# A change to a kernel

A Trainium2 kernel in raw Bass. Each change is traced through the code before it is run; then its result is given, and at the end why.

## The inputs

From the reference program:

~~~python
D_MODEL = 1024
BATCH = 1
SEQ = 512
DEPTH = 2
HEAD_DIM = 64
FOX_HEADS = 6
DIFF_HEADS = 4
DIFF_QK_DIM = 32
DIFF_V_DIM = 64
DSA_HEADS = 6
DSA_KV_DIM = 64
IDX_HEADS = 4
IDX_DIM = 64
DSA_TOPK = 256
ROPE_THETA = 500000.0
ROPE_FRACTION = 4
Q_BLOCK = 128
NORM_EPS = 1e-6
FFN_HIDDEN = -(-8 * D_MODEL // (3 * 256)) * 256
MIX_WIDTH = FOX_HEADS * HEAD_DIM + DIFF_HEADS * DIFF_V_DIM + DSA_HEADS * HEAD_DIM
SPLIT_SIZES = (
    FOX_HEADS * HEAD_DIM,
    FOX_HEADS * HEAD_DIM,
    FOX_HEADS * HEAD_DIM,
    FOX_HEADS,
    DIFF_HEADS * 2 * DIFF_QK_DIM,
    DIFF_HEADS * 2 * DIFF_QK_DIM,
    DIFF_HEADS * DIFF_V_DIM,
    DSA_HEADS * HEAD_DIM,
    DSA_KV_DIM,
    DSA_KV_DIM,
    IDX_HEADS * IDX_DIM,
    IDX_DIM,
    IDX_HEADS,
)
IN_WIDTH = sum(SPLIT_SIZES)
GRID_W = 64
CTX_LEN = 256
ROPE_THETA_2 = 10000.0
A_HEADS = 8
A_KV_HEADS = 2
A_WINDOW = 128
A_BLOCK = 128
B_HEADS = 8
B_Q_LORA = 384
B_KV_LORA = 256
B_NOPE = 64
B_ROPE = 32
B_V = 64
B_BLOCK = 128
def setup_inputs(seed=0):
    out = dict(first_inputs(seed))
    for name, value in second_inputs(seed + 1).items():
        if name != "x":
            out[name + "_2"] = value
    return out
def setup_inputs(seed=0):
    import zlib
    import numpy as np
    out = dict(_drawn_inputs(seed))
    spreads = {}
    factors = {'attn_norm': 4.018,
     'fox_qn': 8.0,
     'fox_kn': 8.0,
     'diff_qn': 8.0,
     'diff_kn': 8.0,
     'diff_lk1': 4.837,
     'diff_lq2': 2.741,
     'diff_subln': 8.0,
     'dsa_qn': 8.0,
     'dsa_kn': 8.0,
     'ffn_norm': 4.813,
     'ctx_2': 3.185,
     'ada_b_2': 8.0,
     'norm_g_2': 8.0,
     'a_sink_2': 8.0,
     'b_q_norm_g_2': 8.0,
     'b_w_uq_2': 5.306,
     'b_kv_norm_g_2': 8.0,
     'c_rpb_2': 8.0}
    for name, (base, spread) in spreads.items():
        noise = np.random.default_rng([zlib.crc32(name.encode()), seed]).standard_normal(out[name].shape)
        drawn = base * np.exp(spread * noise) if base else spread * noise
        out[name] = __import__('jax').numpy.asarray(drawn.astype(out[name].dtype))
    for name, factor in factors.items():
        out[name] = (out[name] * factor).astype(out[name].dtype)
    return out
~~~

## The kernel

This version passes the check below. Parts that the changes do not touch are left out, as marked.

~~~python
from contextlib import ExitStack
import numpy as np
import concourse.bass as bass
from concourse import mybir
F32 = mybir.dt.float32
F32R = mybir.dt.float32r
ALU = mybir.AluOpType
ACT = mybir.ActivationFunctionType
AX = mybir.AxisListType
ds = bass.ds
P = 128
DM = 1024
KD = DM // P
S = 512
CTX = 256
DEPTH = 2
# ... lines 17 to 97 left out
class Base(dict):
    def add(self, counts, times=1):
        for k, v in counts.items():
            self[k] = self[k] + v * times
    def at(self, counts, i):
        b = Base(self)
        for k, v in counts.items():
            b[k] = self[k] + i * v
        return b
class Chain:
    def __init__(self, sem):
        self.sem, self.n = sem, 1
    def step(self, ins):
        self.n = self.n + 1
        return ins.then_inc(self.sem, 1)
    def wait(self, e):
        if self.n != 1:
            e.wait_ge(self.sem, self.n)
def build_program(nc, I, consts, out):
    ctx = ExitStack()
    with ctx:
        BASE, END = 16512, 229344
        off = [BASE]
        def at(name, shape, dt, offset):
            size = int(np.prod(shape[1:])) * 4
            assert offset + size <= END, (name, offset + size)
            return nc.alloc_sbuf_tensor_at(name, shape, dt, offset=offset)
# ... lines 125 to 132 left out
        cols = fixed("cols", [P, 127])
        rows_l = fixed("rows_l", [P, ROW_W])
        cond = fixed("cond", [P, KD, 2])
        mod = fixed("mod", [P, DEPTH, 24, 2])
        ones = fixed("ones", [P, P])
# ... lines 138 to 152 left out
        R = X0 + KD * S * 4
        xc_t = at("xc_t", [P, KD, CTX], F32, R)
        R2 = R + KD * CTX * 4
        h1_hi = at("h1_hi", [P, KD, S], F32R, R)
        h1_lo = at("h1_lo", [P, KD, S], F32R, R + 16384)
        proj = at("proj", [P, NT, IN_W], F32, R + 32768)
        PJ_END = R + 32768 + 44192
        squares = at("squares", [P, NT, 512], F32, PJ_END + 38432)
        o_all1 = at("o_all1", [P, KD, S], F32, R)
        idx_t = at("idx_t", [P, 2 * 384 + 512], F32, PJ_END + 4096)
        o1_hi = at("o1_hi", [P, KD, S], F32R, R + 32768)
# ... lines 164 to 169 stand in the diff
        rope_tmp = at("rope_tmp", [P, 4, 256], F32, PJ_END)
        small = at("small", [P, 920], F32, PJ_END + 12288)
# ... lines 172 to 185 left out
        o1_early_hi = at("o1_early_hi", [P, 3, S], F32R, R + 18432)
        o1_early_lo = at("o1_early_lo", [P, 3, S], F32R, R)
        fold_part = at("fold_part", [P, S], F32, R + 16384)
# ... lines 189 to 276 left out
        vecs = at("vecs", [127, P], F32, R + 19000 - 19000 % 32)
        pad_rows = at("pad_rows", [CH, 16, 128], F32, PJ_END + 24576)
        ps = ctx.enter_context(nc.psum_tensor("ps", [P, 8, 512], F32))
# ... lines 280 to 285 stand in the diff
        sems = {}
        def semaphore(name):
            sems[name] = ctx.enter_context(nc.semaphore(name))
            return sems[name]
        class Signals:
            pass
        sig = Signals()
        sig.x_loaded = semaphore("x_loaded")
        sig.x_half0 = semaphore("x_half0")
        sig.x_half1 = semaphore("x_half1")
        sig.consts = semaphore("consts")
        sig.pad_done = semaphore("pad_done")
        sig.pad_store = semaphore("pad_store")
        sig.out_stored = semaphore("out_stored")
        sig.out_scaled = semaphore("out_scaled")
        sig.w_high_done = semaphore("w_high_done")
        sig.w_low_done = semaphore("w_low_done")
        sig.w_used = semaphore("w_used")
        sig.bank_done = semaphore("bank_done")
        sig.evac_act = semaphore("evac_act")
        sig.evac_vec = semaphore("evac_vec")
        sig.sq_ready = semaphore("sq_ready")
        sig.sq_added = semaphore("sq_added")
        sig.ctx_copied = semaphore("ctx_copied")
        sig.gate_scaled = semaphore("gate_scaled")
        sig.silu_scaled = semaphore("silu_scaled")
        sig.sum_step = semaphore("sum_step")
        sig.root_ready = semaphore("root_ready")
        sig.inv_ready = semaphore("inv_ready")
        sig.full_ready = semaphore("full_ready")
        sig.part_high = semaphore("part_high")
        sig.part_low = semaphore("part_low")
        sig.ctx_part = semaphore("ctx_part")
        sig.staged_ready = semaphore("staged_ready")
        sig.qk_bank = semaphore("qk_bank")
        sig.qk_ready = semaphore("qk_ready")
        sig.scores_ready = semaphore("scores_ready")
        sig.max_ready = semaphore("max_ready")
        sig.probs_ready = semaphore("probs_ready")
        sig.probs_turned = semaphore("probs_turned")
        sig.turned_ready = semaphore("turned_ready")
        sig.turned_second = semaphore("turned_second")
        sig.sum_inverse = semaphore("sum_inverse")
        sig.o_ready = semaphore("o_ready")
        sig.o_done = semaphore("o_done")
        sig.eps_ready = semaphore("eps_ready")
        sig.parts_squared = semaphore("parts_squared")
        sig.parts_summed = semaphore("parts_summed")
        sig.parts_rooted = semaphore("parts_rooted")
        sig.parts_ready = semaphore("parts_ready")
        sig.gate_signed = semaphore("gate_signed")
        sig.gate_logs = semaphore("gate_logs")
        sig.gate_ready = semaphore("gate_ready")
        sig.gates_summed = semaphore("gates_summed")
        sig.gate_copied = semaphore("gate_copied")
        sig.gate_low = semaphore("gate_low")
        sig.idx_rotated = semaphore("idx_rotated")
        sig.z_store0 = semaphore("z_store0")
        sig.z_store1 = semaphore("z_store1")
        sig.z_load0 = semaphore("z_load0")
        sig.silu_ready = semaphore("silu_ready")
        sig.prod_ready = semaphore("prod_ready")
        sig.bias_load0 = semaphore("bias_load0")
        sig.bias_load1 = semaphore("bias_load1")
        sig.bias_raw0 = semaphore("bias_raw0")
        sig.bias_raw1 = semaphore("bias_raw1")
        sig.bias_masked = semaphore("bias_masked")
        sig.bias_stored = semaphore("bias_stored")
        sig.pool_prep = semaphore("pool_prep")
        sig.mod_ready = semaphore("mod_ready")
        sig.side_landed = semaphore("side_landed")
        sig.ada_landed0 = semaphore("ada_landed0")
        sig.ada_landed1 = semaphore("ada_landed1")
        sig.ada_half = semaphore("ada_half")
# ... lines 360 to 365 stand in the diff
        sig.gate_stored = semaphore("gate_stored")
        sig.gate_landed = semaphore("gate_landed")
        sig.x_copied = semaphore("x_copied")
        sig.idx_staged = semaphore("idx_staged")
        sig.idx_turned = semaphore("idx_turned")
        sig.idx_copied = semaphore("idx_copied")
        sig.idx_scores = semaphore("idx_scores")
        sig.idx_relu = semaphore("idx_relu")
        sig.idx_used = semaphore("idx_used")
        sig.combined = semaphore("combined")
        sig.inverse_wide = semaphore("inverse_wide")
        sig.qk_high = semaphore("qk_high")
        sig.wide_ready = semaphore("wide_ready")
        sig.o_scaled = semaphore("o_scaled")
        sig.fold_ready = semaphore("fold_ready")
        sig.fold_taken = semaphore("fold_taken")
        sig.pair_squared = semaphore("pair_squared")
        sig.pair_summed = semaphore("pair_summed")
        sig.pair_rooted = semaphore("pair_rooted")
        sig.pair_inverse = semaphore("pair_inverse")
        sig.pair_wide = semaphore("pair_wide")
        sig.pair_done = semaphore("pair_done")
        sig.keep_ready = semaphore("keep_ready")
        sig.half_scored = semaphore("half_scored")
        sig.sink_ready = semaphore("sink_ready")
        sig.sink_exp = semaphore("sink_exp")
        sig.rope_staged = semaphore("rope_staged")
        sig.keys_staged = semaphore("keys_staged")
        sig.pair_staged = semaphore("pair_staged")
        names = list(sems)
        landed = [ctx.enter_context(nc.semaphore(f"w_landed{i}")) for i in range(2)]
        vec_chain, act_chain, pool_chain, pe_chain, sp_chain = (
            ctx.enter_context(nc.semaphore(n)) for n in ("vec_steps", "act_steps", "pool_steps", "pe_steps", "sp_steps"))
        stands_alone = ctx.enter_context(nc.semaphore("stands_alone"))
        def alone(e):
            e.sem_inc(stands_alone, 1)
# ... lines 402 to 417 left out
        def gate_piece(e, B, j, row, rows_landed):
# ... lines 419 to 421 left out
            e.tensor_tensor(w, w, row[:].unsqueeze(1).to_broadcast([P, 2, DM]), ALU.mult).then_inc(sig.w_gated, 1)
# ... lines 423 to 427 left out
        def claim(e, bank):
            if bank in bank_free:
                name, value = bank_free[bank]
                e.wait_ge(sems[name], value)
# ... lines 432 to 452 left out
        class Product(Stage):
# ... lines 454 to 489 left out
            def columns(self, i):
                return self.width
# ... lines 492 to 530 left out
            def tensor(self, e, B, L, ch):
# ... lines 532 to 534 left out
                for b, i, odd in self.each(B):
                    k0, width = self.k_at, self.columns(i)
                    for j, nk in enumerate(self.kts):
# ... lines 538 to 541 left out
                        for (n, m, t0, nt), kk in self.spots(i, nk):
                            k, bank = k0 + kk, self.bank(i, n)
                            cols = slice(m * P, (m + 1) * P)
# ... lines 545 to 551 left out
                            if self.mode == "tok":
                                mm = three(e, ps[:, bank, 0:width], wh[:, kk, :], wl[:, kk, :],
                                           self.hi[:, k, cols], self.lo[:, k, cols], "h", st, sp)
                            else:
                                mm = three(e, ps[:, bank, 0:nt], wh[:, kk, cols], wl[:, kk, cols],
# ... lines 557 to 566 left out
                                self.beside(e, b, L, i, j, n)
                        k0 += nk
        class Modulation:
# ... lines 570 to 575 stand in the diff
                    src = by_k(I["ada_w_2"], 4 * half, 4, slice(512 * g, 512 * g + 512), L)
                    e.dma_start(ada_w[:, 4 * half:4 * half + 4, :], src).then_inc(sems[f"ada_landed{half}"], 16)
            def multiply(self, e, B, g, half, ch):
                e.wait_ge(sems[f"ada_landed{half}"], B[f"ada_landed{half}"] + 16 * (g + 1))
                if g >= 2 and half == 0:
                    e.wait_ge(sig.ada_done, B["ada_done"] + g - 1)
                for k in range(4 * half, 4 * half + 4):
                    ch.wait(e)
                    for v in range(2):
                        acc, w, c = ada_acc[:, 2 * (g % 2) + v, :], ada_w[:, k, :], cond[:, k, v:v + 1]
                        if k == 0:
                            ins = e.tensor_scalar(acc, w, c, None, ALU.mult)
                        else:
                            ins = e.scalar_tensor_tensor(out=acc, in0=w, scalar=c, in1=acc, op0=ALU.mult, op1=ALU.add)
                        if k % 4 == 3 and v == 1:
                            ins.then_inc(sig.ada_added if half else sig.ada_half, 1)
                        else:
                            ch.step(ins)
                if half == 0:
                    e.wait_ge(sig.ada_half, B["ada_half"] + g + 1)
# ... lines 596 to 614 stand in the diff
            def view(self, c=None, heads=None):
                c, heads = (self.c, self.heads) if c is None else (c, heads)
                return proj[:, :, c:c + heads * self.width].rearrange("p t (h w) -> p t h w", h=heads)
            def table(self, base):
                return small[:, base:base + 140].rearrange("p (t g) -> p t g", t=NT)[:, :, self.at:self.at + self.heads]
        class InProduct(Product):
# ... lines 621 to 627 left out
            def __init__(self, hi, lo, norm):
# ... lines 629 to 631 left out
                self.counts.update({"sum_step": 1, "root_ready": 1, "inv_ready": 1, "side_landed": 16 * 4,
                                    "parts_squared": n, "parts_summed": n, "parts_rooted": n, "parts_ready": n,
# ... lines 634 to 636 left out
            def columns(self, i):
                return sum(b - a for a, b in IN_GROUPS[i][1])
# ... lines 639 to 711 left out
            def square(self, e, B, p):
# ... lines 713 to 717 left out
                e.activation(squares[:, :, 0:n], proj[:, :, x.c:x.c + n], ACT.Square).then_inc(sig.parts_squared, 1)
            def root(self, e, B, p):
                x = self.parts[p]
                e.wait_ge(sig.parts_summed, B["parts_summed"] + p + 1)
                e.activation(x.table(140), x.table(0), ACT.Sqrt, scale=1.0 / x.width, bias=eps_col[:, 0:1]).then_inc(sig.parts_rooted, 1)
            def gate_logs(self, e, B, ch):
# ... lines 724 to 726 left out
                ch.wait(e)
                e.activation(small[:, 492:516], small[:, 468:492], ACT.Ln, bias=ones[:, 0:1]).then_inc(sig.gate_logs, 1)
            def gate_copy(self, e, B):
                e.wait_ge(sig.gates_summed, B["gates_summed"] + 1)
                e.activation(gate_t[:], ps[0:70, 7, :], ACT.Copy, scale=-1.0).then_inc(sig.gate_copied, 1)
# ... lines 732 to 735 left out
            def relu_index(self, e, B, n):
                w = (self.rounds[n][0] + 1) * P
                e.wait_ge(sig.idx_scores, B["idx_scores"] + n + 1)
                for half in range(2):
# ... lines 740 to 742 left out
                    e.activation(relu_s[:, m % 4, 0:w], ps[:, 6 + half, 0:w], ACT.Relu, scale=HD ** -0.5).then_inc(sig.idx_relu, 1)
# ... lines 744 to 783 left out
            def prepare(self, e, B, L, ch):
# ... lines 785 to 790 left out
                ch.wait(e)
                row = self.row
                ch.step(e.tensor_tensor_reduce(small[:, 588:620], row("diff_lq1"), row("diff_lk1"), 1.0, 0.0, ALU.mult, ALU.add, lam[:, 0:1]))
                ch.wait(e)
# ... lines 795 to 797 left out
            def gate_signs(self, e, B, ch):
                zf, az, lg, mn = self.gate_fields()
                self.evacuated(e, B, 1)
                ch.wait(e)
                ch.step(e.tensor_tensor(zf, proj[:, :, FF:FF + FH], bc(self.row("fox_fb").unsqueeze(1), [P, NT, FH]), ALU.add))
                ch.wait(e)
                ch.step(e.tensor_scalar(mn, zf, 0.0, None, ALU.min))
                e.scalar_tensor_tensor(out=az, in0=zf, scalar=-1.0, in1=zf, op0=ALU.mult, op1=ALU.max).then_inc(sig.gate_signed, 1)
            def gate_sums(self, e, B, L, ch):
                zf, az, lg, mn = self.gate_fields()
                lf = small[:, 640:920].rearrange("p (t c) -> p t c", t=NT)
                e.wait_ge(sig.gate_logs, B["gate_logs"] + 1)
                ch.wait(e)
# ... lines 811 to 813 left out
                ch.wait(e)
# ... lines 815 to 822 left out
            def turn(self, e, ch, x, heads, width):
                half = width // 8
# ... lines 825 to 859 left out
            def weigh_index(self, e, B, ch, n):
                t, c = self.rounds[n]
                w, sc = (t + 1) * P, score_tile(t)
                for half in range(2):
# ... lines 864 to 869 left out
                    add = cst("causal")[:, 512 - w:512] if h == 0 else sc
# ... lines 871 to 968 left out
        class AddOut(Evac):
# ... lines 970 to 975 left out
            def vector(self, e, B, L, st, i, ch):
                follow, last = Base(B), self.follow and i == st.groups - 1
                follow.add(st.counts)
                for n, m, t0, nt in st.order():
# ... lines 980 to 982 left out
                    if self.gate is None:
                        e.tensor_tensor(x, ps[:, bank, 0:nt], x, ALU.add).then_inc(sig.evac_vec, 1)
                    else:
                        g = mod[:, self.gate, 16 + k, (0 if t0 == 0 else 1):(1 if t0 == 0 else 2)]
                        e.scalar_tensor_tensor(out=x, in0=ps[:, bank, 0:nt], scalar=g, in1=x, op0=ALU.mult, op1=ALU.add).then_inc(sig.evac_vec, 1)
# ... lines 988 to 993 left out
        class SiluOut(Evac):
# ... lines 995 to 1000 left out
            def scalar(self, e, B, L, st, i, ch):
                done = 0
                for n, m, t0, nt in st.order():
                    par = m % 2
                    if t0 == 0:
                        e.wait_ge(sems[f"z_store{par}"], B[f"z_store{par}"] + 16 * (m // 2))
# ... lines 1007 to 1010 left out
                    if t0 + nt == st.tokens:
                        e.wait_ge(sig.evac_act, B["evac_act"] + done)
                        e.dma_start(z_dram[:, self.k0 + i * 4 + m, 0:st.tokens], self.buf[:, par, 0:st.tokens]).then_inc(sems[f"z_store{par}"], 16)
        class LatentOut(Evac):
# ... lines 1015 to 1023 left out
                return {"sq_ready": st.tiles, "sq_added": n, "part_high": st.all_banks, "part_low": st.all_banks}
# ... lines 1025 to 1028 left out
            def scalar(self, e, B, L, st, i, ch):
                e.wait_ge(sig.combined, B["combined"])
                for n, m, t0, nt in st.order():
# ... lines 1032 to 1036 left out
                    if t0:
                        ins.then_inc(sig.sq_ready, 1)
                    e.activation(lat_hi[:, c, t0:t0 + nt], src, ACT.Copy, scale=self.gain(c)).then_inc(sig.part_high, 1)
            def vector(self, e, B, L, st, i, ch):
                ch.wait(e)
                for n, m, t0, nt in st.order():
                    c = self.k0 + m
                    e.wait_ge(sig.part_high, B["part_high"] + n + 1)
                    e.scalar_tensor_tensor(out=lat_lo[:, c, t0:t0 + nt], in0=ps[:, st.bank(i, n), 0:nt], scalar=self.gain(c),
                                           in1=lat_hi[:, c, t0:t0 + nt].bitcast(F32), op0=ALU.mult, op1=ALU.subtract).then_inc(sig.part_low, 1)
            def gpsimd(self, e, B, L, st, i, ch):
                n = 0
                for m in range(st.tiles):
                    c = self.k0 + m
                    if self.added(c):
                        e.wait_ge(sig.sq_ready, B["sq_ready"] + m + 1)
# ... lines 1053 to 1056 left out
                        e.tensor_tensor(total, total, self.squared(c), ALU.add).then_inc(sig.sq_added, 1)
# ... lines 1058 to 1082 left out
        class QueriesUp(Product):
# ... lines 1084 to 1098 left out
            def scalar(self, e, B, L, ch):
                for b, i, odd in self.each(B):
                    self.cuts(e, b, i, odd, cut_high)
                    if i == 0:
# ... lines 1103 to 1106 left out
                        ins.then_inc(sig.root_ready, 1)
                        e.wait_ge(sig.inv_ready, B["inv_ready"] + 1)
                    self.evac.scalar(e, b, L, self, i, ch)
            def vector(self, e, B, L, ch):
                for b, i, odd in self.each(B):
                    self.cuts(e, b, i, odd, cut_low)
                    if i == 0:
                        e.wait_ge(sig.root_ready, B["root_ready"] + 1)
# ... lines 1115 to 1129 left out
        class GateUp(Product):
            ring = 7
            late = ("bank_done", "gate_scaled", "silu_ready", "silu_scaled", "prod_ready", "part_high", "part_low", "sum_step", "root_ready", "inv_ready")
            def __init__(self, hi, lo, evac, norm):
# ... lines 1134 to 1137 left out
                self.counts.update({"sum_step": 1, "root_ready": 1, "inv_ready": 1})
                self.ada = Modulation()
                self.counts.update(self.ada.counts)
            def sync(self, e, B, L, ch):
                for b, i, odd in self.each(B):
# ... lines 1143 to 1145 left out
                    if i == 0:
                        e.wait_ge(sig.sq_ready, B["sq_ready"])
                    if 0 < i <= self.ada.GROUPS:
                        self.ada.load(e, B, L, i - 1)
            def scalar(self, e, B, L, ch):
                for b, i, odd in self.each(B):
# ... lines 1152 to 1158 stand in the diff
                        cut_low(e, b, 1, KD * 256)
                    else:
                        self.norm.invert_wide(e, b)
                    if 0 < i <= self.ada.GROUPS:
                        self.ada.multiply(e, B, i - 1, 0, ch)
                    self.evac.gates(e, b, self, i)
                    cut_low(e, b, 2, self.next_size if i == FFG - 1 else KD * 256)
                    if 0 < i <= self.ada.GROUPS:
                        self.ada.multiply(e, B, i - 1, 1, ch)
                    if 1 < i <= self.ada.GROUPS + 1:
                        self.ada.take(e, B, L, i - 2)
# ... lines 1170 to 1199 left out
        class GatedOut(Evac):
# ... lines 1201 to 1209 left out
            def scalar(self, e, B, L, st, i, ch):
# ... lines 1211 to 1213 left out
                for m in range(2):
                    e.wait_ge(sig.prod_ready, B["prod_ready"] + m + 1)
                    e.activation(act_hi[:, i * 2 + m, :], gated[:, m, :], ACT.Copy).then_inc(sig.part_high, 1)
# ... lines 1217 to 1225 left out
            def products(self, e, B, st, i):
# ... lines 1227 to 1230 left out
                for m in range(2):
                    e.wait_ge(sig.part_high, B["part_high"] + m + 1)
# ... lines 1233 to 1304 left out
        class Gained(Stage):
# ... lines 1306 to 1312 left out
            def scalar(self, e, B, L, ch):
                def square(k):
# ... lines 1315 to 1317 left out
                    e.activation(dst, x_t[:, k, :], ACT.Square).then_inc(sig.sq_ready, 1)
                for k in range(KD):
                    e.wait_ge(sig.evac_vec, B["evac_vec"] - KD + k + 1)
                    e.activation(h1_hi[:, k, :], x_t[:, k, :], ACT.Copy, scale=self.gain(k)).then_inc(sig.part_high, 1)
# ... lines 1322 to 1328 left out
            def cut_chunk(self, e, B, k):
                e.wait_ge(sig.part_high, B["part_high"] + k + 1)
# ... lines 1331 to 1334 left out
            def gpsimd(self, e, B, L, ch):
                for k in range(1, KD):
                    e.wait_ge(sig.sq_ready, B["sq_ready"] + k + 1)
                    if k > 1:
                        e.wait_ge(sig.sq_added, B["sq_added"] + k - 1)
                    e.tensor_tensor(square_sum[:], square_sum[:], self.squares_[:, k % 2, :], ALU.add).then_inc(sig.sq_added, 1)
# ... lines 1341 to 1346 left out
            def sum_wide(self, e, B):
                claim(e, 7)
                e.wait_ge(sig.sq_added, B["sq_added"])
                e.matmul(ps[:, 7, :], ones[:], square_sum[:], start=True, stop=True).then_inc(sig.sum_step, 1)
                release(7, B, ("root_ready", 1))
            def root(self, e, B, dst, src):
                e.wait_ge(sig.sum_step, B["sum_step"] + 1)
                e.activation(dst, src, ACT.Sqrt, scale=1.0 / DM, bias=eps_col[:, 0:1]).then_inc(sig.root_ready, 1)
# ... lines 1355 to 2039 left out
        VEC_AT, n = {}, 0
# ... lines 2041 to 2111 left out
                ch.step(e.tensor_copy(band_r[:, 0:P], cst("before")))
# ... lines 2113 to 2154 left out
        class CausalPairs(Stage):
# ... lines 2156 to 2302 left out
            def scalar(self, e, B, L, ch):
# ... lines 2304 to 2341 left out
                def shift(u):
                    half = 64 * (self.units[u].n % 2)
# ... lines 2344 to 2372 left out
            def vector(self, e, B, L, ch):
# ... lines 2374 to 2391 left out
                def low_part(k):
                    e.wait_ge(sig.part_high, B["part_high"] + k + 1)
# ... lines 2394 to 2420 left out
            def gpsimd(self, e, B, L, ch):
# ... lines 2422 to 2424 left out
                e.tensor_copy(keys_twice[:].rearrange("p t (c w) -> p t c w", c=2),
                              bc(key.unsqueeze(2), [P, NT, 2, 64])).then_inc(sig.keys_staged, 1)
                def add_halves(u):
                    n = self.units[u].n
                    half = slice(64 * (n % 2), 64 * (n % 2) + 64)
                    e.wait_ge(sig.staged_ready, B["staged_ready"] + u + 2)
                    e.wait_ge(sig.fold_ready, B["fold_ready"] + n + 1)
                    e.tensor_tensor(o_diff[half, n // 2, :], wide1[u % 2][half, :], fold_part[half, :], ALU.add).then_inc(sig.fold_taken, 1)
                    e.wait_ge(sig.fold_taken, B["fold_taken"] + n + 1)
                for u, x in enumerate(self.units):
# ... lines 2435 to 2452 left out
                    e.wait_ge(sig.o_done, B["o_done"] + u + 1)
                    dst = wide1[u % 2][:] if x.kind == "diff" else o_all1[:, x.chunk, :]
                    e.tensor_tensor(dst, o_raw1[u % 2][:], wide1[u % 2][:], ALU.mult).then_inc(sig.o_scaled, 1)
        class ContextIn(Stage):
# ... lines 2457 to 2462 left out
            def rows(self, e, B, ch):
# ... lines 2464 to 2466 left out
                ch.wait(e)
# ... lines 2468 to 2488 left out
        class ModNorm(Stage):
# ... lines 2490 to 2504 left out
            def cut_chunk(self, e, B, k):
                for src, nt, t0, v in self.summed if k else ():
                    e.wait_ge(sig.sq_ready, B["sq_ready"] + self.nv * k + v + 1)
# ... lines 2508 to 2510 left out
                    e.tensor_tensor(total, total, self.squared(k, t0, nt), ALU.add).then_inc(sig.sq_added, 1)
            def cut_piece(self, e, B):
                pass
            def scalar(self, e, B, L, ch):
                if not self.context:
                    e.activation(stat[:, 0:1], eps_col[:, 0:1], ACT.Sqrt)
                for k in range(KD):
                    for src, nt, t0, v in self.summed:
# ... lines 2519 to 2521 left out
                        e.activation(self.squared(k, t0, nt), src[:, k, :], ACT.Square).then_inc(sig.sq_ready, 1)
# ... lines 2523 to 2529 left out
                e.activation(mod_inv[:, 0:n], ps[:, self.sum_bank, 0:n], ACT.Sqrt, scale=1.0 / DM, bias=eps_col[:, 0:1]).then_inc(sig.root_ready, 1)
                for k in range(KD):
# ... lines 2532 to 2534 left out
                    ins.then_inc(sig.part_high, 1)
# ... lines 2536 to 2554 left out
            def vector(self, e, B, L, ch):
                e.wait_ge(sig.root_ready, B["root_ready"] + 1)
                e.reciprocal(mod_inv[:], mod_inv[:]).then_inc(sig.inv_ready, 1)
                e.wait_ge(sig.inv_ready, B["inv_ready"] + 1)
                for a, b in ((0, NT), (NT, NA)):
                    e.tensor_copy(mod_stage[:, a:b, :], bc(mod_inv[:, a:b].unsqueeze(2), [P, b - a, P])).then_inc(sig.staged_ready, 1)
# ... lines 2561 to 2576 left out
                def low(k):
                    e.wait_ge(sig.part_high, B["part_high"] + k + 1)
                    for src, nt, t0, v in self.halves:
                        ins = e.scalar_tensor_tensor(out=h2_lo[:, k, t0:t0 + nt], in0=mod_full[:, k % 2, t0:t0 + nt], scalar=self.shift(k, v),
                                                     in1=h2_hi[:, k, t0:t0 + nt].bitcast(F32), op0=ALU.add, op1=ALU.subtract)
# ... lines 2582 to 2590 left out
                    low(k)
        class ModGain(Stage):
            counts = {"mod_ready": 1}
# ... lines 2594 to 2606 stand in the diff
            aside = True
            def __init__(self, parts, tmp):
                self.parts, self.tmp = parts, tmp
            def vector(self, e, B, L, ch):
                for n, (x, h, pr, f) in enumerate(self.parts):
                    cs, sn = (bc(cst(g + f).rearrange("p (t d) -> p t d", t=NT).unsqueeze(2), [P, NT, h, pr]) for g in ("cos", "sin"))
# ... lines 2613 to 2617 left out
        def stage_keys(e, kv):
            key = qkv_a[:, :, 512 + 64 * kv:576 + 64 * kv]
            e.tensor_copy(key_stage[kv][:].rearrange("p t (c w) -> p t c w", c=2),
                          bc(key.unsqueeze(2), [P, NA, 2, 64])).then_inc(sig.keys_staged, 1)
# ... lines 2622 to 2624 left out
            def vector(self, e, B, L, ch):
                e.wait_ge(sig.combined, B["combined"])
                stage_keys(e, 0)
# ... lines 2628 to 2634 stand in the diff
        class GateIn(Stage):
            aside = joined = True
            def sync(self, e, B, L, ch):
# ... lines 2638 to 2640 left out
        class RowsProduct(WideProduct):
            PIECES = 4
            def __init__(self, src, hi, lo):
                self.src, self.hi, self.lo = src, hi, lo
                self.pieces, self.next_size, self.groups, self.first_bank = self.PIECES, 0, 1, 0
                self.paced, self.all_banks, self.first_size = KD, 2 * NT, 2 * DM
                self.counts = {"piece": self.pieces, "pair": self.pieces // 2, "w_high_done": self.pieces,
                               "w_low_done": self.pieces, "w_used": self.pieces - 1}
            def sync(self, e, B, L, ch):
# ... lines 2650 to 2656 left out
                for t in range(NT):
                    e.wait_ge(sig.x_copied, B["x_copied"] + t + 1)
                    e.wait_ge(sig.out_scaled, B["out_scaled"] + t + 1)
                    e.dma_start(out[0, t * P:(t + 1) * P, :], out_rows[:, t, :]).then_inc(sig.out_stored, 16)
                e.wait_ge(sig.out_stored, B["out_stored"] + 16 * NT)
            def half(self, t, h):
                return out_rows[:, t, 512 * h:512 * h + 512]
            def scalar(self, e, B, L, ch):
                def square(t, h):
                    e.wait_ge(sig.x_turned, B["x_turned"] + 2 * t + h + 1)
                    if t:
                        e.wait_ge(sig.sq_ready, B["sq_ready"] + 2 * t + h - 1)
                    e.activation(out_squares[:, h, :], ps[:, 2 * t + h, :], ACT.Square, accum_out=out_sum[:, 2 * t + h:2 * t + h + 1]).then_inc(sig.sq_ready, 1)
# ... lines 2670 to 2674 left out
                for t in range(NT):
                    square(t, 1)
                    e.wait_ge(sig.sq_added, B["sq_added"] + t + 1)
                    e.wait_ge(sig.sq_ready, B["sq_ready"] + 2 * t + 2)
                    e.activation(out_inv[:, t:t + 1], out_sum[:, 2 * t + 1:2 * t + 2], ACT.Sqrt, scale=1.0 / DM,
                                 bias=out_base[:, t:t + 1]).then_inc(sig.root_ready, 1)
# ... lines 2681 to 2683 left out
                    e.activation(self.half(t, 0), self.half(t, 0), ACT.Copy, scale=out_inv[:, t:t + 1]).then_inc(sig.out_scaled, 1)
            def vector(self, e, B, L, ch):
# ... lines 2686 to 2690 left out
                for t in range(NT):
                    e.wait_ge(sig.sq_ready, B["sq_ready"] + 2 * t + 1)
                    ch.step(e.tensor_tensor(self.half(t, 0), ps[:, 2 * t, :], final_row[:, 0:512], ALU.mult))
                    e.tensor_scalar(out_base[:, t:t + 1], out_sum[:, 2 * t:2 * t + 1], 1.0 / DM, EPS, ALU.mult, ALU.add).then_inc(sig.sq_added, 1)
                    e.wait_ge(sig.root_ready, B["root_ready"] + t + 1)
                    ch.wait(e)
# ... lines 2697 to 2700 left out
            def tensor(self, e, B, L, ch):
                for bank in range(2 * NT):
# ... lines 2703 to 2705 left out
                    if bank == 7:
                        e.wait_ge(sig.o_done, B["o_done"])
                    for c in range(4):
                        e.matmul(ps[:, bank, c * P:(c + 1) * P], x_t[:, 4 * h + c, t * P:(t + 1) * P], ident, start=c == 0, stop=False, is_transpose=True)
                for j in range(self.pieces):
# ... lines 2711 to 2714 left out
                    for bank in range(2 * NT):
                        t, h = bank // 2, bank % 2
                        half, tokens = slice(512 * h, 512 * h + 512), slice(t * P, (t + 1) * P)
# ... lines 2718 to 2760 left out
        def window_mla_units():
# ... lines 2762 to 2764 left out
            whole = [(t, 0, NT, None) for t in range(NT)]
# ... lines 2766 to 2869 left out
        def enter(e, B, before, but=()):
            for n in sorted({n for s in before for n, v in s.counts.items() if v and n not in STREAM + but}):
                e.wait_ge(sems[n], B[n])
        def run(e, engine, ch, barrier=True):
            for n in SIGNALS[engine]:
                e.sem_inc(sems[n], HEAD_START if n in PIPELINED else 1)
# ... lines 2876 to 2878 left out
            def play(e, B, L, stages, before):
                for s in stages:
                    f, used = METHODS[engine](s)
                    if used:
                        if barrier and before and not s.joined:
# ... lines 2884 to 2890 left out
                            ch.wait(e)
                            alone(e)
                        f(e, B, L, ch)
                    B.add(s.counts)
# ... lines 2895 to 2897 left out
            for L in range(DEPTH):
# ... lines 2899 to 2906 left out
                   "vector": method("vector", lambda s: s.vector), "tensor": method("tensor", lambda s: s.tensor),
                   "gpsimd": method("gpsimd", lambda s: s.gpsimd)}
        PIPELINED = ("qk_bank", "scores_ready", "max_ready", "probs_ready", "probs_turned", "turned_ready", "o_ready", "o_done")
# ... lines 2910 to 2916 stand in the diff
            "tensor": ["ada_done", "bank_done", "sum_step", "qk_bank", "scores_ready", "probs_turned", "o_ready", "gates_summed",
                       "x_turned", "idx_turned", "idx_scores", "inverse_wide", "pair_summed", "pair_wide", "half_scored"],
            "gpsimd": ["sq_added", "silu_scaled", "staged_ready", "bias_masked", "pool_prep", "o_scaled", "pair_squared", "pair_staged", "rope_staged", "fold_taken"],
# ... lines 2920 to 2958 left out
~~~

## The check

Each version is built for the chip and then run in the instruction-level simulator with its race detector on. The run must end, and the outputs must be finite and agree with the reference within bounds. A version can fail by a data race, a semaphore race, a deadlock, NaN or inf, wrong values, a read of memory that it has not written, or a refusal by the build. The simulator fills memory that was never written with NaN and refuses most reads of bytes that still belong to an earlier tile.

## Change 1, to the kernel above

~~~diff
--- before.py
+++ after.py
@@ -164,6 +164,7 @@
         o1_lo = at("o1_lo", [P, KD, S], F32R, R + 49152)
         ada_w = at("ada_w", [P, KD, 512], F32, R + 106496)
         ada_acc = at("ada_acc", [P, 4, 512], F32, R + 69632)
+        mod_rows = [at(f"mod_rows{i}", [P, 512], F32, R + 65536 + 2048 * i) for i in range(2)]
         relu_s = at("relu_s", [P, 4, S], F32, PJ_END + 16384)
         tri_wide = at("tri_wide", [P, S], F32, PJ_END + 16384 + 6144)
         idx_keys = at("idx_keys", [P, NT, 128], F32, PJ_END + 9216)
@@ -280,6 +281,7 @@
         flat = ps[:].rearrange("p b c -> p (b c)")
         mod_full = at("mod_full", [P, 2, ALL], F32, B1 + 18432)
         z_dram = nc.dram_tensor("z_scratch", [P, KD, ALL], F32).ap()
+        mod_dram = nc.dram_tensor("mod_scratch", [DEPTH, 2, 3 * DM], F32).ap()
         gate_dram = nc.dram_tensor("gate_scratch", [KD, P], F32).ap()
         pad_dram = nc.dram_tensor("bias_scratch", [CH // 2, 16, 2, 128], F32).ap()
         masked_dram = nc.dram_tensor("masked_scratch", [CH // 2, P, 2, 2, 256], F32).ap()
@@ -360,6 +362,8 @@
         sig.ada_added = semaphore("ada_added")
         sig.ada_done = semaphore("ada_done")
         sig.ada_taken = semaphore("ada_taken")
+        sig.mod_stored = semaphore("mod_stored")
+        sig.mod_landed = semaphore("mod_landed")
         sig.cond_ready = semaphore("cond_ready")
         sig.x_turned = semaphore("x_turned")
         sig.w_gated = semaphore("w_gated")
@@ -570,6 +574,7 @@
             SHARE, GROUPS = 4, 6
             per = {"ada_landed0": 16, "ada_landed1": 16, "ada_half": 1, "ada_added": 1, "ada_done": 1, "ada_taken": 1}
             counts = {k: 6 * v for k, v in per.items()}
+            counts.update({"mod_stored": 16 * 6, "mod_landed": 32})
             def load(self, e, B, L, g):
                 for half, free in enumerate(("ada_half", "ada_added")):
                     e.wait_ge(sems[free], B[free] + g)
@@ -596,19 +601,21 @@
             def total(self, e, B, g):
                 e.wait_ge(sig.ada_added, B["ada_added"] + g + 1)
                 e.wait_ge(sig.ada_taken, B["ada_taken"] + g)
-                for m in range(self.SHARE):
-                    for v in range(2):
-                        mm = e.matmul(ps[:, 7, 2 * m + v:2 * m + v + 1], ada_acc[:, 2 * (g % 2) + v, m * P:(m + 1) * P], ones[:, 0:1],
-                                      start=True, stop=True)
+                for v in range(2):
+                    mm = e.matmul(ps[64 * v:64 * v + 64, 7, :], ones[:, 0:64], ada_acc[:, 2 * (g % 2) + v, :], start=True, stop=True)
                 mm.then_inc(sig.ada_done, 1)
             def take(self, e, B, L, g):
                 e.wait_ge(sig.ada_done, B["ada_done"] + g + 1)
-                alone(e)
-                at = L * 24 + g * self.SHARE
-                e.tensor_tensor(mod[:].rearrange("p l k v -> p (l k) v")[:, at:at + self.SHARE, :],
-                                ps[:, 7, 0:2 * self.SHARE].rearrange("p (k v) -> p k v", v=2),
-                                cols[:, VEC_AT["ada_b_2"] + at:VEC_AT["ada_b_2"] + at + self.SHARE].unsqueeze(2).to_broadcast([P, self.SHARE, 2]),
-                                ALU.add).then_inc(sig.ada_taken, 1)
+                if g >= 2:
+                    e.wait_ge(sig.mod_stored, B["mod_stored"] + 16 * (g - 1))
+                e.tensor_copy(mod_rows[g % 2][:], ps[:, 7, :]).then_inc(sig.ada_taken, 1)
+            def store(self, e, B, L, g):
+                e.wait_ge(sig.ada_taken, B["ada_taken"] + g + 1)
+                e.dma_start(mod_dram[L, :, 512 * g:512 * g + 512], mod_rows[g % 2][0:P:64, :]).then_inc(sig.mod_stored, 16)
+            def columns(self, e, B, L):
+                e.wait_ge(sig.mod_stored, B["mod_stored"] + 16 * self.GROUPS)
+                for v in range(2):
+                    e.dma_start(mod[:, L, :, v], mod_dram[L, v, :].rearrange("(k p) -> p k", p=P), allow_slow_non_contiguous=True).then_inc(sig.mod_landed, 16)
         class Part:
             def __init__(self, c, heads, width, at_, gains, turn):
                 self.c, self.heads, self.width, self.at, self.gains, self.turn = c, heads, width, at_, gains, turn
@@ -1152,7 +1159,11 @@
                     if i == 0:
                         self.norm.root_wide(e, b)
                     self.cuts(e, b, i, odd, cut_high)
+                    if i == self.ada.GROUPS + 2:
+                        self.ada.columns(e, B, L)
                     self.evac.scalar(e, b, L, self, i, ch)
+                    if 1 < i <= self.ada.GROUPS + 1:
+                        self.ada.store(e, B, L, i - 2)
             def vector(self, e, B, L, ch):
                 for b, i, odd in self.each(B):
                     if i:
@@ -2594,13 +2605,17 @@
             aside = True
             joined = True
             def vector(self, e, B, L, ch):
-                e.wait_ge(sig.ada_taken, B["ada_taken"])
+                e.wait_ge(sig.mod_landed, B["mod_landed"])
+                a = VEC_AT["ada_b_2"]
+                whole = mod[:].rearrange("p l k v -> p (l k) v")
+                ch.step(e.tensor_tensor(whole, whole, cols[:, a:a + 48].unsqueeze(2).to_broadcast([P, 48, 2]), ALU.add))
                 a = VEC_AT["b_q_norm_g_2"]
                 q = cols[:, a:a + QL // P]
                 ch.step(e.tensor_scalar(q, q, (BN + BR) ** -0.5, None, ALU.mult))
                 a = VEC_AT["norm_g_2"]
                 m = mod[:, :, KD:2 * KD, :]
                 g = cols[:, a:a + 16].rearrange("p (l k) -> p l k", l=DEPTH).unsqueeze(3)
+                ch.wait(e)
                 e.scalar_tensor_tensor(out=m, in0=m, scalar=1.0, in1=bc(g, [P, DEPTH, KD, 2]), op0=ALU.add, op1=ALU.mult).then_inc(sig.mod_ready, 1)
         class Rotary2(Stage):
             counts = {"combined": 1}
@@ -2628,7 +2643,7 @@
         class GateOut(Stage):
             aside = joined = True
             def sync(self, e, B, L, ch):
-                e.wait_ge(sig.ada_taken, B["ada_taken"])
+                e.wait_ge(sig.mod_ready, B["mod_ready"])
                 e.dma_start(gate_dram.rearrange("k p -> p k"), mod[:, 1, 16:24, 0], allow_slow_non_contiguous=True).then_inc(sig.gate_stored, 16)
         def across(row):
             return bass.AP(row.tensor, 0, [[0, P], [1, DM]])
@@ -2910,7 +2925,7 @@
         HEAD_START = 16
         SIGNALS = {
             "sync": ["consts", "x_half0", "x_half1", "side_landed", "ada_landed0", "ada_landed1", "out_stored", "gate_stored", "gate_landed"],
-            "scalar": ["x_loaded", "out_scaled", "turned_second", "o_done", "sq_ready", "root_ready", "part_high", "qk_ready", "qk_high", "probs_ready", "parts_squared", "parts_rooted", "gate_logs", "gate_copied", "z_store0",
+            "scalar": ["x_loaded", "mod_stored", "mod_landed", "out_scaled", "turned_second", "o_done", "sq_ready", "root_ready", "part_high", "qk_ready", "qk_high", "probs_ready", "parts_squared", "parts_rooted", "gate_logs", "gate_copied", "z_store0",
                        "z_store1", "silu_ready", "cond_ready", "idx_copied", "idx_relu", "evac_act", "ctx_part", "ctx_copied", "wide_ready", "fold_ready", "pair_rooted", "sink_exp", "bias_raw0", "bias_raw1", "bias_stored"],
             "vector": ["eps_ready", "parts_summed", "parts_ready", "gate_signed", "gate_ready", "gate_low", "idx_rotated", "idx_staged", "ada_taken", "ada_half", "ada_added", "inv_ready", "full_ready", "part_low", "gate_scaled", "max_ready", "turned_ready", "sum_inverse",
                        "prod_ready", "x_copied", "w_gated", "mod_ready", "idx_used", "combined", "evac_vec", "keys_staged", "pair_inverse", "pair_done", "keep_ready", "sink_ready"],
~~~

### Trace

1. The hunks in order.
- `mod_rows[0..1]`: [P,512] F32 at R+65536 and R+67584.
- `mod_dram`: [2,2,3072] in DRAM.
- New semaphores `mod_stored` and `mod_landed`, with counts 96 and 32 per GateUp.
- `total`: two matmuls into bank 7, partitions 0-63 and 64-127, all 512 columns.
- `take`: a bank-7 copy to `mod_rows[g % 2]`, with a `mod_stored` wait for g >= 2. `alone(e)` and the bias add leave.
- `store` and `columns`: DMAs on the scalar queue.
- `GateUp.scalar`: `columns` at i=8, `store(i-2)` at i=2..7.
- ModGain: waits `mod_landed`, adds the bias over all 48 columns, and adds a `ch.wait`.
- GateOut: waits `mod_ready`.
- SIGNALS: both new names are listed under scalar.

2. Space. Each `mod_rows` tile is 512*4 = 2048 bytes, so the pair covers R+65536 to R+69632. `o1_lo` starts at R+49152 and holds 8*512*4 = 16384 bytes, ending at R+65536. `ada_acc` starts at R+69632. The pair fits that gap exactly. `proj` (R+32768 to R+76960) covers it too, as it covers `ada_acc`, which is live in the same stage. Placements of the gated and activation tiles are left out and cannot be checked.

3. The matmul. The output is `ps[64*v:64*v+64, 7, :]`, `ones[:, 0:64]` is stationary, and the moving operand is 512 columns. Row m is the sum over p of `ada_acc[p, n]`, so rows 0 and 64 hold the sums for v=0 and v=1. The output is 512 fp32, exactly one bank. Does the second `start=True` clear the first result? The Trainium skill's PSUM page says a `first_mm` clears bits, not data, on the bank and the quadrants written; v=0 uses quadrants 0-1 and v=1 quadrants 2-3. Both groups are single matmuls. Both are harmless.

4. Bank 7 reuse. `total(g)` waits `ada_taken` at B+g, and `take(g)` raises it after the full-bank copy. The norm sum in bank 7 is read by the scalar root at i=0. Vector passes `invert_wide` at i=0 before its first `multiply` at i=1, and `total(0)` waits `ada_added`. The wider write is therefore still after the root. All 128 partitions are written before `tensor_copy` reads them.

5. Layout of the result. `store` sends `mod_rows[g % 2][0:P:64, :]`, two partitions of 512, to `mod_dram[L, :, 512g:512g+512]`. The partition step lies in dim 0 of a DMA operand and the shapes are [2,512] on both sides. `columns` reads 3072 values as `(k p) -> p k`, with k = 24, into `mod[:, L, :, v]`. The old index was g*4+m for columns m*128..; the new k is (512g+128m)/128 = 4g+m, the same.

6. Bias and gain. ModGain adds `cols[:, a:a + 48]` over (l k), 2*24 = 48. The old code added the same column at L*24 + g*4 + m. The following read of `mod` is behind `ch.wait(e)`, and the vector step on `q` touches other columns. Both layers' 32 `mod_landed` increments are needed in full at B, so no partial count is used there. GateOut reads after `mod_ready`, which comes after the final write.

7. Deadlock question. Scalar at i=2 ends with `store(0)`, waiting for `take(0)` in vector's i=2. Before it, vector needs cuts and evacuations at i=2, whose scalar parts stand before `store` in `GateUp.scalar`. `take(2)` at vector i=4 needs `store(0)` from scalar i=2. At the end, `store(5)` is at i=7 and `columns` at i=8, below FFG = 2816/256 = 11. No cycle shows, although the call site of `total` and part of the evacuations are left out.

8. Reuse of `mod_rows` by count. The wait is `e.wait_ge(sig.mod_stored, B["mod_stored"] + 16 * (g - 1))`.
- g=0, 1: no wait, first use of each slot.
- g=2: waits B+16, meant as "store(0) landed", then overwrites `mod_rows[0]`.
- g=3: waits B+32, meant as store(1).
- g=5: waits B+64, meant as store(3).

Can another increment meet the g=2 wait? `store(1)` waits only for `ada_taken` B+2, which `take(1)` raises at vector i=3 without any `mod_stored` wait. Scalar issues `store(1)` at the end of i=3; vector's `take(2)` is in i=4. Both stores can be in flight when the wait is polled, with 32 increments possible against a threshold of 16.

9. Does the queue order close it? Both DMAs are issued from scalar. The skill's DMA page states that completion is not FIFO per issuing engine, and that two DMAs in flight on one semaphore can pass a threshold through a mix of increments; it asks for one semaphore per in-flight slot. Each store has an outer dim of 2, so it uses few engines, but data landing still ends independently. No scalar wait for `mod_stored` stands between the stores; the one in `columns` comes after them. The question stays open as a fault.

10. Comparison with other streams. `SiluOut` uses `z_store{par}` by parity with `16 * (m // 2)`, and `bias_load0/1` and `w_landed{i}` are split by slot likewise. `ada_landed` is one per half, but `load(g)` waits `ada_half`/`ada_added` at B+g, so one load per semaphore is in flight. `out_stored` is waited at its full total. `mod_stored` alone is waited partway with a second slot's DMA outstanding.

11. Later g. For g=3, `store(2)` follows `take(2)` but not the arrival of `store(1)`; B+32 can again be met by stores 1 and 2 together. Same pattern to g=5. `columns` waits B+96, the full total, so the DRAM read is ordered after all writes. In layer 1, `take(0)` and `take(1)` follow layer 0's completed stores through `columns` and the stages after it.

12. Removing `alone(e)`: `take` now reads PSUM and writes its own tile; `cols` and `mod` are no longer touched there. Its purpose is not in the printed lines, and no data order hangs on it.

13. Weighing. Values, shapes, space and PSUM use all hold. The partway wait on `mod_stored` in `take`, first met at g=2, can be satisfied by increments of either store, and the tile it guards is then overwritten. The resulting overwrite would also be a data hazard, but the ambiguous wait comes first. The forecast is a semaphore race; the remaining doubt is whether the detector treats DMAs of one queue as ordered.

Verdict before the run: it fails with a semaphore race (chance of passing: 24 in 100).

### Result

The version failed with a semaphore race.

~~~text
SemaphoreRace: DVE (I-4942) waits for semaphore $170 mod_stored >= 17, which can be met by Activation (I-1375) (incremented it to 17) and also by Activation (I-1391) (incremented it to 33): on hardware the wait may pass after either.
~~~

## Trying a fix

Steps 8 to 11 already found this. DVE's `take(2)` waits for `mod_stored >= 17`, head start 1 plus 16. Activation's I-1375, likely `store(0)`, brings the count to 17, and I-1391, likely `store(1)`, brings it to 33. One repair is a semaphore per `mod_rows` slot.

~~~diff
--- before.py
+++ after.py
@@ -363,5 +363,6 @@
         sig.ada_done = semaphore("ada_done")
         sig.ada_taken = semaphore("ada_taken")
-        sig.mod_stored = semaphore("mod_stored")
+        sig.mod_stored0 = semaphore("mod_stored0")
+        sig.mod_stored1 = semaphore("mod_stored1")
         sig.mod_landed = semaphore("mod_landed")
         sig.cond_ready = semaphore("cond_ready")
@@ -575,5 +576,5 @@
             per = {"ada_landed0": 16, "ada_landed1": 16, "ada_half": 1, "ada_added": 1, "ada_done": 1, "ada_taken": 1}
             counts = {k: 6 * v for k, v in per.items()}
-            counts.update({"mod_stored": 16 * 6, "mod_landed": 32})
+            counts.update({"mod_stored0": 16 * 3, "mod_stored1": 16 * 3, "mod_landed": 32})
             def load(self, e, B, L, g):
                 for half, free in enumerate(("ada_half", "ada_added")):
@@ -608,11 +609,12 @@
                 e.wait_ge(sig.ada_done, B["ada_done"] + g + 1)
                 if g >= 2:
-                    e.wait_ge(sig.mod_stored, B["mod_stored"] + 16 * (g - 1))
+                    e.wait_ge(sems[f"mod_stored{g % 2}"], B[f"mod_stored{g % 2}"] + 16 * (g // 2))
                 e.tensor_copy(mod_rows[g % 2][:], ps[:, 7, :]).then_inc(sig.ada_taken, 1)
             def store(self, e, B, L, g):
                 e.wait_ge(sig.ada_taken, B["ada_taken"] + g + 1)
-                e.dma_start(mod_dram[L, :, 512 * g:512 * g + 512], mod_rows[g % 2][0:P:64, :]).then_inc(sig.mod_stored, 16)
+                e.dma_start(mod_dram[L, :, 512 * g:512 * g + 512], mod_rows[g % 2][0:P:64, :]).then_inc(sems[f"mod_stored{g % 2}"], 16)
             def columns(self, e, B, L):
-                e.wait_ge(sig.mod_stored, B["mod_stored"] + 16 * self.GROUPS)
+                for par in range(2):
+                    e.wait_ge(sems[f"mod_stored{par}"], B[f"mod_stored{par}"] + 16 * (self.GROUPS // 2))
                 for v in range(2):
                     e.dma_start(mod[:, L, :, v], mod_dram[L, v, :].rearrange("(k p) -> p k", p=P), allow_slow_non_contiguous=True).then_inc(sig.mod_landed, 16)
@@ -2926,5 +2928,5 @@
         SIGNALS = {
             "sync": ["consts", "x_half0", "x_half1", "side_landed", "ada_landed0", "ada_landed1", "out_stored", "gate_stored", "gate_landed"],
-            "scalar": ["x_loaded", "mod_stored", "mod_landed", "out_scaled", "turned_second", "o_done", "sq_ready", "root_ready", "part_high", "qk_ready", "qk_high", "probs_ready", "parts_squared", "parts_rooted", "gate_logs", "gate_copied", "z_store0",
+            "scalar": ["x_loaded", "mod_stored0", "mod_stored1", "mod_landed", "out_scaled", "turned_second", "o_done", "sq_ready", "root_ready", "part_high", "qk_ready", "qk_high", "probs_ready", "parts_squared", "parts_rooted", "gate_logs", "gate_copied", "z_store0",
                        "z_store1", "silu_ready", "cond_ready", "idx_copied", "idx_relu", "evac_act", "ctx_part", "ctx_copied", "wide_ready", "fold_ready", "pair_rooted", "sink_exp", "bias_raw0", "bias_raw1", "bias_stored"],
             "vector": ["eps_ready", "parts_summed", "parts_ready", "gate_signed", "gate_ready", "gate_low", "idx_rotated", "idx_staged", "ada_taken", "ada_half", "ada_added", "inv_ready", "full_ready", "part_low", "gate_scaled", "max_ready", "turned_ready", "sum_inverse",
~~~

Each slot's next store follows the `take` that waited for its previous one, so thresholds B+16 and B+32 each have one meaning. `columns` takes both totals of 48, together the old 96. One more semaphore is used. The remaining risk is a fault hidden by the first: the left-out position of GateOut against ModGain, or a left-out tile over `mod_rows`. A pass is likely. Chance of passing: 77 in 100.

The patched version passed the check.

The run confirms that the split signals end the race and that neither risk in the forecast shows in the simulator; the patched version was not run on a chip. The patch cures the fault: stores of the two slots may still overlap, and nothing of the change is given up, at the price of one more semaphore. `mod_landed` needs no like repair, since ModGain waits for its full total. The printed lines settle which stores the two increments belong to: past the head start of 1 only `store` raises `mod_stored`, and scalar issues `store(0)` before `store(1)`, so I-1375 is `store(0)`, which brought it from 1 to 17, and I-1391 is `store(1)`, which brought it to 33.

## Why change 1 failed

The rule that decides the case is on the Trainium skill's DMA page: completion is not FIFO per issuing engine, and two DMAs in flight on one semaphore can fill each other's count. Before the change `take` wrote each group straight into its own columns of `mod`, so there was no slot to free and no store to count.

A chip is exposed too. With an outer dim of 2 the page's rule gives k=2, so each DMA adds 14 at issue. Two stores give 28 above base, past 16 before data need have landed. `take(2)` could then overwrite `mod_rows[0]` while it is still being read. How often that happens is not run.

The trace in hindsight. The forecast was right. Steps 8 and 9 decided it.

Step 2 is false in "`proj` (R+32768 to R+76960) covers it too, as it covers `ada_acc`": `ada_acc` is 8192 bytes, R+69632 to R+77824, so `proj` covers all but its last 864 bytes.

The result settles step 13's doubt for this wait: the detector does not treat the increments of these two DMAs of one queue as landing in order. The pass of the patched version supports steps 3 to 7 in the simulator. Step 2 on space, step 7 on the call site of `total`, and step 12 on `alone(e)` rested on left-out lines. The data hazard named in step 13 follows from the same wait, and the split semaphores close it.

To carry over. When a change adds DMAs that share a semaphore, such as double-buffered stores, check whether a wait takes a partial count that another DMA, possibly in flight, also raises. If it does, the count does not show which DMA landed, even when one queue issued both. An increment that the wait does not count is safe when it is ordered after the wait, or after the increments that the wait counts.
